# A change to a kernel

A Trainium2 kernel in raw Bass. Each change is traced through the code before it is run; then its result is given, and at the end why.

## The inputs

From the reference program:

~~~python
D_MODEL = 1024
BATCH = 1
SEQ = 1024
DEPTH = 1
DEC_BATCH = 8
DEC_SEQ = 4
PAST_LEN = 8192
PAGE_SIZE = 128
DN_HEADS = 6
DN_DK = 64
DN_DV = 64
DN_QK = DN_HEADS * DN_DK
DN_WIDTH = DN_HEADS * DN_DV
CONV_W = 4
ML_HEADS = 6
ML_DK = 64
ML_DV = 64
ML_QK = ML_HEADS * ML_DK
ML_WIDTH = ML_HEADS * ML_DV
S5_WIDTH = D_MODEL - DN_WIDTH - ML_WIDTH
S5_GROUP = 16
S5_GROUPS = S5_WIDTH // S5_GROUP
S5_P = 64
N_MEM = 256
X_HEADS = 4
X_HD = 128
X_WIDTH = X_HEADS * X_HD
D_FF = 4 * D_MODEL
CHUNK = 64
EPS = 1e-6
IN_SIZES = (DN_QK, DN_QK, DN_WIDTH, DN_HEADS, DN_HEADS, DN_WIDTH,
            ML_QK, ML_QK, ML_WIDTH, ML_HEADS, ML_HEADS, ML_WIDTH, S5_WIDTH)
P_IN = 2 * DN_QK + 2 * DN_WIDTH + 2 * DN_HEADS + 2 * ML_QK + 2 * ML_WIDTH + 2 * ML_HEADS + S5_WIDTH
CONV_CH = 2 * DN_QK + DN_WIDTH
kernel_name = 'hybrid_deltanet_mlstm_s5_decoder_step'
~~~

The reference program's inputs, by name, type and shape:

~~~text
x_prompt: float32 [1, 1024, 1024]
x_sample: float32 [8, 4, 1024]
mem_prompt: float32 [1, 256, 1024]
state_dn_conv: float32 [1, 8, 3, 1152]
state_dn_s: float32 [1, 8, 6, 64, 64]
state_ml_c: float32 [1, 8, 6, 64, 64]
state_ml_n: float32 [1, 8, 6, 64]
state_ml_m: float32 [1, 8, 6]
state_ssm_re: float32 [1, 8, 16, 64]
state_ssm_im: float32 [1, 8, 16, 64]
cache_mem_k: float32 [1, 8, 256, 4, 128]
cache_mem_v: float32 [1, 8, 256, 4, 128]
norm_mix: float32 [1, 1024]
w_in: float32 [1, 1024, 3352]
dn_conv_w: float32 [1, 4, 1152]
dn_a_log: float32 [1, 6]
dn_dt_bias: float32 [1, 6]
dn_norm: float32 [1, 64]
ml_i_bias: float32 [1, 6]
ml_f_bias: float32 [1, 6]
ml_norm: float32 [1, 64]
s5_lam_re: float32 [1, 16, 64]
s5_lam_im: float32 [1, 16, 64]
s5_log_dt: float32 [1, 16]
s5_b_re: float32 [1, 16, 64, 16]
s5_b_im: float32 [1, 16, 64, 16]
s5_c_re: float32 [1, 16, 16, 64]
s5_c_im: float32 [1, 16, 16, 64]
s5_d: float32 [1, 16, 16]
s5_w_glu: float32 [1, 256, 256]
s5_b_glu: float32 [1, 256]
w_out: float32 [1, 1024, 1024]
norm_x: float32 [1, 1024]
norm_mem: float32 [1, 1024]
w_xq: float32 [1, 1024, 512]
w_xk: float32 [1, 1024, 512]
w_xv: float32 [1, 1024, 512]
w_xo: float32 [1, 512, 1024]
norm_ff: float32 [1, 1024]
w_ff1: float32 [1, 1024, 4096]
w_ff2: float32 [1, 4096, 1024]
norm_final: float32 [1024]
~~~

## The kernel

This version passes the check below. Parts that the changes do not touch are left out, as marked.

~~~python
from contextlib import ExitStack
import numpy as np
import concourse.bass as bass
from concourse import mybir
F32 = mybir.dt.float32
ALU = mybir.AluOpType
ACT = mybir.ActivationFunctionType
AX = mybir.AxisListType
P = 128
D = 1024
KT = D // P
SEQ, DB, DS = 1024, 8, 4
T = SEQ + DB * DS
NB, BW = 3, T // 3
# ... lines 15 to 21 left out
CONV = 9
EXT = SEQ + 3 + DB * (DS + 3)
# ... lines 24 to 46 left out
for _name, _w in (("ident", 128), ("ones", 128), ("heads", 128), ("rowsel", 5 * 3 * 128), ("colsel", 2 * 2 * 9),
# ... lines 48 to 53 left out
        self.eng, self.sem, self.n, self.reg, self.per = eng, sem, 0, None, 0
    def value(self):
        return self.n if self.reg is None else self.reg * self.per + self.n
    def __call__(self, ins, wait=True):
# ... lines 58 to 68 left out
def blk(b):
    return slice(b * BW, (b + 1) * BW)
# ... lines 71 to 77 left out
def build(nc, t, o, upto=9):
    ctx = ExitStack()
    with ctx:
# ... lines 81 to 87 left out
        def sem(name):
            if name not in sems:
                sems[name] = nc.alloc_semaphore(name=name)
            return sems[name]
# ... lines 92 to 103 left out
        feat = sb("feat", [P, 17 + CONV, T])
        u = feat[:, 0:2, :]
        zml = feat[:, 2:14, :]
        qkv = feat[:, 14:14 + CONV, :]
        zg = feat[:, 14 + CONV:17 + CONV, :]
        rows = sb("rows", [P, 2, T])
# ... lines 110 to 113 left out
        acc = sb("acc", [P, EXT])
        ps = [ctx.enter_context(nc.psum_tensor(f"ps{i}", [P, 512], F32)) for i in range(8)]
        ident, ones, heads = (cst[:, k * 128:(k + 1) * 128] for k in range(3))
        def pcol(name, k=0, n=1):
            return par[:, PC[name] + k:PC[name] + k + n]
        xv = regA[:, :].rearrange("p (k t) -> p k t", k=KT)
        hv = regH[:, :].rearrange("p (k t) -> p k t", k=KT)
        ring = [regW[:, s * KT * P:(s + 1) * KT * P] for s in range(3)]
        class Carve:
            def __init__(self, reg):
                self.reg, self.at = reg, 0
            def __call__(self, cols):
                self.at += cols
                assert self.at <= self.reg.shape[1], self.at
                return self.reg[:, self.at - cols:self.at]
# ... lines 129 to 161 left out
        with nc.Block() as block:
            @block.sync
            def _(sp_):
                sp_.dma_start(par[:, :], t["par"]).then_inc(sem("par_in"), 16)
                sp_.dma_start(cst[:, :], t["cst"][:, 0:384]).then_inc(sem("cst_in"), 16)
                for b in range(NB):
                    sp_.dma_start(xv[:, :, blk(b)], t["xT"][:, :, blk(b)]).then_inc(sem(f"x{b}"), 16)
                for n in range(3):
                    sp_.dma_start(ring[n], t["w_in"][n]).then_inc(sem(f"w{n}"), 16)
                with sp_.Fori(0, L1) as i:
# ... lines 172 to 174 left out
                with sp_.Fori(0, L2 + 1) as i:
# ... lines 176 to 189 left out
            def _(pool):
# ... lines 191 to 213 left out
                with pool.Fori(1, ST) as s:
                    products(s)
            @block.tensor
            def _(pe):
# ... lines 218 to 227 left out
                for b in range(NB):
                    pe.wait_ge(sem("sumsq_ready"), (b + 1) * KT)
                    pe.matmul(ps[5 + b][:, 0:BW], ones, acc[:, blk(b)], start=True, stop=True).then_inc(sem("sumsq_ps"), 1)
# ... lines 231 to 266 left out
                def turn(n, loads, s, half, norm, third, i=0):
# ... lines 268 to 275 left out
                    if norm:
# ... lines 277 to 284 left out
                with pe.Fori(1, L1) as i:
                    turn(i * 3 + 3, i + 2, i, i // 4, True, True, i)
                with pe.Fori(0, L2) as i:
# ... lines 288 to 294 left out
            def _(act):
                step = Steps(act, sem("act_step"))
                act.wait_ge(sem("par_in"), 16)
                for b in range(NB):
                    act.wait_ge(sem(f"x{b}"), 16)
                    for k in range(KT):
# ... lines 301 to 303 left out
                        act.activation(ext[:, 3 + (n % 2) * BW:3 + (n % 2 + 1) * BW], xv[:, k, blk(b)], ACT.Square)\
# ... lines 305 to 340 left out
                def silu(j):
                    act.wait_ge(sem("conv_ready"), j + 1)
                    alone(act, j, sem("par_in"), 16)
                    act.activation(qkv[:, j, 0:SEQ], acc[:, 0:SEQ], ACT.Silu).then_inc(sem("silu_ready"), 1)
                    act.activation(by_seq(qkv[:, j, SEQ:T]), by_seq(acc[:, SEQ + 3:SEQ + 3 + DB * 7], 7)[:, :, 0:DS],
# ... lines 346 to 351 left out
                def qk_turn(i, n, z):
# ... lines 353 to 360 left out
                    for b in range(NB):
                        act.wait_ge(sem("l2_ps"), i * NB + (b + 1))
                        act.activation(acc[:, blk(b)], ps[6 + b % 2][:, 0:BW], ACT.Sqrt,
# ... lines 364 to 377 left out
                with act.Fori(1, L1) as i:
                    qk_turn(i, i * 3 + 3, i * 2)
                with act.Fori(0, L2) as i:
# ... lines 381 to 398 left out
            def _(dve):
                step = Steps(dve, sem("dve_step"))
                for b in range(NB):
                    for k in range(KT):
# ... lines 403 to 405 left out
                        if k == 0:
                            dve.tensor_copy(acc[:, blk(b)], sq).then_inc(sem("sumsq_ready"), 1)
                        else:
                            dve.tensor_tensor(acc[:, blk(b)], acc[:, blk(b)], sq, ALU.add).then_inc(sem("sumsq_ready"), 1)
                        dve.wait_ge(sem("sumsq_ready"), n + 1)
                for b in range(NB):
                    dve.wait_ge(sem("root_ready"), b + 1)
                    step(dve.reciprocal(qkv[:, 0, blk(b)], qkv[:, 1, blk(b)]))
                    for k in range(KT):
                        dve.scalar_tensor_tensor(hv[:, k, blk(b)], xv[:, k, blk(b)], pcol("mix", k), qkv[:, 0, blk(b)],
# ... lines 416 to 425 left out
                step(dve.tensor_scalar(S(KR), S(TH), 0.15915494309189535, ROUND, ALU.mult, ALU.add))
                step(dve.tensor_scalar(S(KR), S(KR), ROUND, None, ALU.subtract))
                for part in (TWO_PI_HI, TWO_PI_MID, TWO_PI_LO):
                    step(dve.scalar_tensor_tensor(S(TH), S(KR), -part, S(TH), ALU.mult, ALU.add))
                step(dve.tensor_scalar(S(SIN), S(TH), PI, -PI, ALU.min, ALU.max))
                step(dve.scalar_tensor_tensor(S(COS), S(SIN), -1.0, S(SIN), ALU.mult, ALU.min))
                dve.tensor_scalar(S(COS), S(COS), HALF_PI, None, ALU.add).then_inc(sem("s5_angle"), 1)
# ... lines 433 to 435 left out
                step(dve.tensor_scalar(S(X1), S(X1), 1.0, None, ALU.subtract))
                tt2(S(X3), lr, lr, ALU.mult)
                tt2(S(X4), li, li, ALU.mult)
                tt2(S(X3), S(X3), S(X4), ALU.add)
# ... lines 440 to 442 left out
                tt2(S(X3), S(X3), S(X4), ALU.add)
# ... lines 444 to 446 left out
                tt2(S(X3), S(X3), S(X4), ALU.subtract)
# ... lines 448 to 452 left out
                for z in (1, 2, 4):
# ... lines 454 to 460 left out
                    tt2(FL[:, 0, :, z + 1:2 * z + 1], q1, q2, ALU.subtract)
                    tt2(q1, ar, zi, ALU.mult)
                    tt2(q2, ai, zr, ALU.mult)
                    tt2(FL[:, 1, :, z + 1:2 * z + 1], q1, q2, ALU.add)
                step(dve.memset(small[:, 0:1], 64.0 * EPS))
                step(dve.memset(small[:, 1:2], 64.0))
                def s5_tables(s):
# ... lines 468 to 474 left out
                    step(dve.scalar_tensor_tensor(bsc[:, 0:128], br, cr, t1[:, 0:128], ALU.mult, ALU.subtract))
                    dve.scalar_tensor_tensor(bsc[:, 128:256], bi, cr, t2[:, 0:128], ALU.mult, ALU.add)\
# ... lines 477 to 480 left out
                    while z < SEQ:
# ... lines 482 to 484 left out
                        step(dve.scalar_tensor_tensor(Fr[:, z + 1:2 * z + 1], Fr[:, 1:z + 1], zr, Gr[:, 0:z],
                                                      ALU.mult, ALU.subtract), wait=False)
                        step(dve.scalar_tensor_tensor(Fi[:, z + 1:2 * z + 1], Fi[:, 1:z + 1], zr, Gi[:, 0:z],
                                                      ALU.mult, ALU.add))
# ... lines 489 to 492 left out
                def s5_rotate(s, b):
# ... lines 494 to 498 left out
                    step(dve.tensor_tensor(Gr[:, blk(b)], t1, t2, ALU.add))
# ... lines 500 to 502 left out
                    step(dve.tensor_tensor(Gi[:, blk(b)], t1, t2, ALU.subtract))
                def s5_scan(s):
                    mag = sp[:, MAG, s].unsqueeze(1)
                    step(dve.tensor_scalar(rdec, resets[:, :], mag, None, ALU.mult), wait=False)
                    for c, g in ((0, Gr), (1, Gi)):
                        at0 = by_seq(g[:, SEQ:T])[:, :, 0:1]
                        step(dve.scalar_tensor_tensor(at0, h0[:, c, s, :].unsqueeze(2), mag, at0, ALU.mult, ALU.add))
                    for c, g in ((0, Gr), (1, Gi)):
                        step(dve.tensor_tensor_scan(g[:, 0:SEQ], mag.to_broadcast([P, SEQ]), g[:, 0:SEQ], 0.0,
                                                    ALU.mult, ALU.add))
                    step(dve.tensor_tensor_scan(Gr[:, SEQ:T], rdec, Gr[:, SEQ:T], 0.0, ALU.mult, ALU.add))
                    dve.tensor_tensor_scan(Gi[:, SEQ:T], rdec, Gi[:, SEQ:T], 0.0, ALU.mult, ALU.add)\
                       .then_inc(sem("g_ready"), 1)
                    dve.wait_ge(sem("g_ready"), s + 1)
                def s5_states(s):
                    for b in range(NB):
# ... lines 519 to 526 left out
                        step(dve.tensor_tensor(hr[b % 2], t1, pt1, ALU.subtract))
                        dve.scalar_tensor_tensor(hn[b % 2], t2, -1.0, pt2, ALU.mult, ALU.subtract)\
# ... lines 529 to 534 left out
                def s5_outputs(s, half):
                    for b in range(NB):
                        dve.wait_ge(sem("y_ps"), s * NB + (b + 1))
                        dve.scalar_tensor_tensor(u[:, half, blk(b)], u[:, half, blk(b)], par[:, PC["dsel"]:PC["dsel"] + ST][:, s].unsqueeze(1),
                                                 ps[5][:, 0:BW], ALU.mult, ALU.add).then_inc(sem("y_used"), 1)
                def conv(j):
# ... lines 541 to 550 left out
                    step(dve.tensor_scalar(acc[:, 0:CO], ext[:, 0:CO], w[0], None, ALU.mult))
                    for k in range(1, 4):
                        ins = dve.scalar_tensor_tensor(acc[:, 0:CO], ext[:, k:k + CO], w[k], acc[:, 0:CO], ALU.mult, ALU.add)
# ... lines 554 to 558 left out
                def l2(i):
                    dve.wait_ge(sem("silu_ready"), i * 2 + 2)
                    for b in range(NB):
                        dve.wait_ge(sem("l2_root"), i * NB + (b + 1))
                        step(dve.reciprocal(acc[:, blk(b)], acc[:, blk(b)]))
                        step(dve.tensor_tensor(qkv[:, i, blk(b)], qkv[:, i, blk(b)], acc[:, blk(b)], ALU.mult))
                def turn(j, s, half, half_before, n, norm):
# ... lines 566 to 571 left out
                    if norm:
# ... lines 573 to 581 left out
                with dve.Fori(1, 3) as i:
# ... lines 583 to 587 left out
                with dve.Fori(3, L1) as i:
# ... lines 589 to 591 left out
                with dve.Fori(0, L2) as i:
# ... lines 593 to 605 left out
                step(dve.tensor_tensor(w1, w1, w2, ALU.add))
                step(dve.tensor_scalar(w1, w1, small[0:6, 3:4], None, ALU.mult))
                step(dve.memset(rows[:, 0, :], 0.0))
                step(dve.tensor_tensor_scan(rows[0:6, 0, 0:SEQ], chunk0, w1[:, 0:SEQ], 0.0, ALU.mult, ALU.add))
                dve.tensor_tensor_scan(rows[0:6, 0, SEQ:T], resets[0:6, :], w1[:, SEQ:T], 0.0, ALU.mult, ALU.add)\
                   .then_inc(sem("r_dve"), 1)
                dve.wait_ge(sem("r_act"), 6)
                step(dve.scalar_tensor_tensor(w1, w1, 0.0, w2, ALU.min, ALU.subtract))
                step(dve.tensor_tensor_scan(w2[:, 0:SEQ], chunk0, w1[:, 0:SEQ], 0.0, ALU.mult, ALU.add))
                step(dve.tensor_tensor_scan(w2[:, SEQ:T], resets[0:6, :], w1[:, SEQ:T], 0.0, ALU.mult, ALU.add))
# ... lines 616 to 620 left out
                step(dve.tensor_tensor_scan(M5[0:6, 2, :], M5[0:6, 0, :], M5[0:6, 1, :], 0.0, ALU.add, ALU.max))
# ... lines 622 to 624 left out
                step(dve.tensor_tensor_scan(rows[0:6, 1, 0:SEQ], w1[:, 0:SEQ], w3[:, 0:SEQ], 0.0, ALU.add, ALU.max))
                step(dve.tensor_tensor(w3, w3, w2, ALU.subtract))
                step(dve.tensor_scalar(rows[32:38, 1, :], w3, -2.0794415416798357, None, ALU.add))
                step(dve.tensor_tensor(w1, w2, rows[0:6, 1, :], ALU.subtract))
# ... lines 629 to 631 left out
                step(dve.tensor_tensor(w2[:, 0:SEQ - CW].rearrange("p (c t) -> p c t", t=CW),
                                       w1[:, CW:SEQ].rearrange("p (c t) -> p c t", t=CW),
                                       before.to_broadcast([6, NC - 1, CW]), ALU.add))
                step(dve.tensor_copy(rows[96:102, 0, CW:SEQ], w2[:, 0:SEQ - CW]))
                step(dve.tensor_tensor(by_seq(w2[:, SEQ:T]), by_seq(w1[:, SEQ:T]),
                                       m5[2][:, :, 0:1].to_broadcast([6, DB, DS]), ALU.add))
# ... lines 638 to 666 left out
        E2 = Carve(acc)
# ... lines 668 to 702 left out
        def go(eng, parts, between, step=None):
# ... lines 704 to 713 left out
            with eng.Fori(1, PT) as it:
# ... lines 715 to 720 left out
            with eng.Fori(PT, PT + STN) as it:
# ... lines 722 to 726 left out
        with nc.Block() as block:
            @block.sync
            def _(q):
# ... lines 730 to 742 left out
                with q.Fori(0, STN - 1) as m:
# ... lines 744 to 1007 left out
            def _(dve):
# ... lines 1009 to 1014 left out
                def fD(ch):
# ... lines 1016 to 1023 left out
                    dve.tensor_tensor(ein[:, 3:6].unsqueeze(2), wide(ps[3])[:, :, w - 1:w], g.unsqueeze(2), ALU.subtract)\
                        .then_inc(sem("ein1"), 1)
                    dve.wait_ge(sem("ein1"), c + 1)
                    step(dve.tensor_tensor(tD[:, :, 0:w], wide(ps[3], 0, w), per_pair(g, w), ALU.subtract))
                    dve.scalar_tensor_tensor(tD[:, :, 0:w], tD[:, :, 0:w], 0.0, causal[:, :, 0:w], ALU.min, ALU.add)\
# ... lines 1029 to 1055 left out
                    dve.tensor_tensor(Sol[v], Sol[v], eye3, ALU.add).then_inc(sem(f"S{v}"), 1)
                def L(chs, k):
                    for ch in chs:
                        v = ch.v
                        dve.wait_ge(sem(f"Sp{v}"), ch.level(lambda n: n - 1, k))
                        dve.tensor_tensor(Sol[v], full(ps[v]), Sol[v], ALU.add).then_inc(sem(f"S{v}"), 1)
                        dve.wait_ge(sem(f"S{v}"), ch.level(lambda n: n, k + 1))
                def fM(ch):
# ... lines 1064 to 1066 left out
                    dve.tensor_tensor(ein[:, 6:9].unsqueeze(2), wide(ps[4])[:, :, w - 1:w], cj.unsqueeze(2), ALU.add)\
                        .then_inc(sem("ein2"), 1)
                    step(dve.tensor_tensor(tL[:, :, 0:w], wide(ps[4], 0, w), per_pair(cj, w), ALU.add))
                    dve.scalar_tensor_tensor(tL[:, :, 0:w], tL[:, :, 0:w], 0.0, causal[:, :, 0:w], ALU.min, ALU.add)\
# ... lines 1071 to 1081 left out
                def rM(ch):
# ... lines 1083 to 1087 left out
                    for s, bank in ((st_c[ch.sv], ps[5]), (st_n[ch.sv], ps[6])):
                        for p in range(NP):
                            ins = dve.scalar_tensor_tensor(s[:, p, :], s[:, p, :], wI[:, p, w - 1:w], bank[:, p * P:(p + 1) * P],
                                                           ALU.mult, ALU.add)
# ... lines 1092 to 1097 left out
                def rD(ch):
# ... lines 1099 to 1101 left out
                    for p in range(NP):
                        ins = dve.scalar_tensor_tensor(s[:, p, :], s[:, p, :], eG[v][:, p, w - 1:w], ps[v][:, p * P:(p + 1) * P],
                                                       ALU.mult, ALU.add)
# ... lines 1105 to 1108 left out
                    dve.wait_ge(sem("b_step"), step.value())
                    dve.wait_ge(sem("state_dn"), c + 1)
                def between():
                    dve.wait_ge(sem("zeroed"), 15)
                go(dve, {"W": lambda ch: None, "fD": fD, "fM": fM, "L": L, "rM": rM, "rD": rD}, between, step)
        if upto < 3:
            return
        clear_semaphores()
        sumr, root = rows[:, 0, :], rows[:, 1, :]
        ring4 = ring + [ext[:, 0:KT * P]]
        memv = zml[:, 6:9, :].rearrange("p k t -> p (k t)")[:, 0:KT * NMEM].rearrange("p (k t) -> p k t", k=KT)
        wk = [regH[:, n * KT * P:(n + 1) * KT * P] for n in range(XH)]
        wv = regH[:, 4096:8192].rearrange("p (k n) -> p k n", k=KT)
        mkT = qkv[:, 7, 0:XH * NMEM].rearrange("p (h m) -> p h m", h=XH)
        mv = qkv[:, 8, 0:2 * XH * XD].rearrange("p (m n) -> p m n", m=2)
        qT, oT = zml[:, 0:4, :], zml[:, 4:8, :]
        prob, probT, qfix = zml[:, 8, 0:1024], zml[:, 9, 0:1024], zml[:, 10, 0:512].rearrange("p (h t) -> p h t", h=XH)
        qm = acc[:, 0:1024].rearrange("p (b h t) -> p b h t", b=DB, h=XH)
        stat = small[:, 4:16].rearrange("p (n h) -> p n h", n=3)
        kc, vc = [qkv[:, 3 + k, 0:1024] for k in range(2)], [qkv[:, 5 + k, 0:1024] for k in range(2)]
        relus = feat[:, 3 * KT, :]
        feat_r, regH_r = rounded("feat", [P, 17 + CONV, T]), rounded("regH", [P, KT, T])
        regW_r, ext_r, rows_r = rounded("regW", [P, 3 * KT * P]), rounded("ext", [P, EXT]), rounded("rows", [P, 2, T])
        h_hi, h_lo = feat_r[:, 0:KT, :], regH_r[:, :, :]
        hid_hi, hid_lo, hid = feat_r[:, KT:2 * KT, :], feat_r[:, 2 * KT:3 * KT, :], feat[:, 2 * KT:3 * KT, :]
        w_hi = [rows_r[:, k, 0:KT * P] for k in range(2)]
        w_lo = [regW_r[:, k * KT * P:(k + 1) * KT * P] for k in range(3)] + [ext_r[:, 0:KT * P]]
        mixed = [qkv[:, k, :] for k in range(3)] + [zml[:, k, :] for k in range(3)] + [u[:, k, :] for k in range(2)]
# ... lines 1137 to 1142 stand in the diff
                  "sc_s sc_max sc_exp sc_p sc_tp sc_t sc_o sc_out y_out relu k_done v_done inv_at inv_sc mem_out h_hi h_lo w_hi w_lo squared hid_lo").split():
            sem(n)
        with nc.Block() as block:
            @block.sync
            def _(q):
                q.dma_start(memv, t["memT"]).then_inc(sem("mem_in"), 16)
                for n in range(XH):
                    q.dma_start(wk[n], t["w_xk"][n]).then_inc(sem("wk_in"), 16)
                q.dma_start(regH[:, 4096:8192], t["w_xv"][0]).then_inc(sem("wv_in"), 16)
                q.dma_start(acc[:, 0:512].rearrange("p (n c) -> p n c", n=2), t["w_glu"].rearrange("n p c -> p n c"))\
                    .then_inc(sem("glu_w"), 16)
                q.dma_start(xv, t["xT"]).then_inc(sem("xr_in"), 16)
                def load(n, k, name, idx, w=KT * P, wait=True):
                    if wait:
                        q.wait_ge(sem("gg"), (n - 4) * 3 + (3 * k + 3))
                    q.dma_start(ring4[k][:, 0:w], t[name][idx]).then_inc(sem(f"r{k}"), 16)
                for n in range(KT):
                    load(n - n % 4, n % 4, "w_out", n, wait=n >= 4)
                for n in range(XH):
                    load(N_Q, n, "w_xq", n)
                for n in range(KT):
                    load(N_O + n - n % 4, n % 4, "w_xo", n, w=XH * P)
                with q.Fori(0, 4) as g:
                    for name, at in (("w_ff1", 0), ("w_ff2", 8)):
                        with q.Fori(0, 2) as j:
                            for k in range(4):
                                load(g * 16 + j * 4 + (N_F + at), k, name, g * 8 + j * 4 + k)
                for b in range(NB):
                    q.wait_ge(sem("n_h"), (2 * NB + b + 1) * KT)
                    q.dma_start(o["yT"][:, :, blk(b)], hv[:, :, blk(b)]).then_inc(sem("y_out"), 16)
                q.wait_ge(sem("y_out"), 48)
            @block.gpsimd
            def _(pool):
                pool.wait_ge(sem("mk_out"), XH)
                pool.dma_start(o["mkT"], mkT).then_inc(sem("mem_out"), 16)
                pool.wait_ge(sem("mv_out"), 2)
                pool.dma_start(o["mv"], mv).then_inc(sem("mem_out"), 16)
                pool.wait_ge(sem("glu_done"), 6)
                for b in range(DB):
                    if b >= 2:
                        pool.wait_ge(sem("k_done"), b - 1)
                    pool.dma_start(kc[b % 2], t["ck"][:, b, :]).then_inc(sem(f"kc{b % 2}"), 16)
                    if b < 2:
                        pool.dma_start(vc[b % 2], t["cv"][:, b, :]).then_inc(sem(f"vc{b % 2}"), 16)
                for b in range(2, DB):
# ... lines 1188 to 1196 stand in the diff
                        pool.wait_ge(sem("w_hi"), m * 4 + (k + 1))
                        pool.tensor_tensor(w_lo[k], ring4[k], w_hi[k % 2], ALU.subtract).then_inc(sem("w_lo"), 1)
            @block.tensor
            def _(pe):
                pe.wait_ge(sem("m_sum"), KT)
                pe.matmul(ps[5][:, 0:NMEM], ones, sumr[:, 0:NMEM], start=True, stop=True).then_inc(sem("m_ps"), 1)
                def mix_sums(j):
                    pe.wait_ge(sem("mix_sq"), j + 1)
                    for b in range(NB):
                        i = j * NB + b
                        if i >= 2:
                            pe.wait_ge(sem("mix_v"), i - 1)
                        pe.matmul(ps[6 + i % 2][:, 0:BW], heads, qkv[:, 3 + j % 2, blk(b)], start=True, stop=True)\
                          .then_inc(sem("mix_ps"), 1)
                mix_sums(0)
                mix_sums(1)
                pe.wait_ge(sem("m_h"), KT)
                pe.wait_ge(sem("wk_in"), 16 * XH)
                for n in range(XH):
                    for k in range(KT):
                        ins = pe.matmul(ps[n // 2][:, (n % 2) * NMEM:(n % 2 + 1) * NMEM], wk[n][:, k * P:(k + 1) * P], memv[:, k, :],
                                        start=(k == 0), stop=(k == KT - 1))
                    if n % 2:
                        ins.then_inc(sem("mk_ps"), 1)
                mix_sums(2)
                pe.wait_ge(sem("wv_in"), 16)
                for m in range(2):
# ... lines 1224 to 1231 left out
                for n in range(2):
                    for b in range(NB):
                        i = n * NB + b
                        if i >= 2:
                            pe.wait_ge(sem("glu_sig"), i - 1)
                        if i < 2:
                            pe.wait_ge(sem("mv_out"), 2)
                        for k in range(2):
                            ins = pe.matmul(ps[3 + i % 2][:, 0:BW], acc[:, n * 256 + k * P:n * 256 + (k + 1) * P], u[:, k, blk(b)],
                                            start=(k == 0), stop=(k == 1))
                        ins.then_inc(sem("glu_ps"), 1)
                def gemm(n, slot, loads, rhs, kt=KT, first=False, blocks=False):
                    pe.wait_ge(sem(f"r{slot}"), loads * 16)
                    for b in range(NB):
                        if not first:
                            pe.wait_ge(sem("ge"), n * 3 + (b - 2))
                        if blocks:
                            pe.wait_ge(sem("n_h"), (b + 1) * KT)
                        for k in range(kt):
                            ins = pe.matmul(ps[b][:, 0:BW], ring4[slot][:, k * P:(k + 1) * P], rhs(k, b),
                                            start=(k == 0), stop=(k == kt - 1))
                        ins.then_inc(sem("gg"), 1)
                pe.wait_ge(sem("mix_done"), 6)
                pe.wait_ge(sem("glu_done"), 6)
                pe.wait_ge(sem("mk_out"), XH)
                for n in range(KT):
                    gemm(n, n % 4, n // 4 + 1, lambda k, b: mixed[k][:, blk(b)], first=n == 0)
                def norm(r):
                    for b in range(NB):
                        pe.wait_ge(sem("n_sum"), (r * KT + KT - 1) * NB + b + 1)
# ... lines 1262 to 1268 stand in the diff
                def scores(i):
                    pe.wait_ge(sem("qfix_ready"), i + 1)
                    for h in range(XH):
                        ins = pe.matmul(ps[h // 2][:, (h % 2) * NMEM:(h % 2 + 1) * NMEM], qfix[:, h, :], mkT[:, h, :], start=True, stop=True)
                    ins.then_inc(sem("at_s"), 1)
                def weighted(i):
                    pe.wait_ge(sem("at_p"), i + 1)
                    for h in range(XH):
                        for m in range(2):
                            ins = pe.transpose(ps[2 + h // 2][:, (h % 2) * 256 + m * P:(h % 2) * 256 + (m + 1) * P],
                                               prob[:, h * NMEM + m * P:h * NMEM + (m + 1) * P], ident)
                    ins.then_inc(sem("at_tp"), 1)
                    pe.wait_ge(sem("at_t"), i * 2 + 2)
                    for h in range(XH):
                        for m in range(2):
                            ins = pe.matmul(ps[4][:, h * P:(h + 1) * P], mv[:, m, h * XD:(h + 1) * XD],
                                            probT[:, h * 256 + m * P:h * 256 + (m + 1) * P], start=(m == 0), stop=(m == 1))
                    ins.then_inc(sem("at_o"), 1)
                pe.wait_ge(sem("ge"), N_O * 3)
                scores(0)
                weighted(0)
                with pe.Fori(1, SEQ // P) as i:
                    pe.wait_ge(sem("at_exp"), i * XH)
                    scores(i)
                    pe.wait_ge(sem("at_out"), i * 1)
                    weighted(i)
                pe.wait_ge(sem("qm_ready"), DB)
# ... lines 1296 to 1311 left out
                for b in range(DB):
                    pe.wait_ge(sem(f"vc{b % 2}"), 16 * (b // 2 + 1))
                    for h in range(XH):
                        for m in range(2):
                            at = (h * 2 + m) * 32 + b * DS
                            ins = pe.matmul(ps[4][:, h * 32 + b * DS:h * 32 + (b + 1) * DS],
                                            vc[b % 2][:, m * 512 + h * XD:m * 512 + (h + 1) * XD], probT[:, at:at + DS],
# ... lines 1319 to 1324 left out
                norm(1)
                def gemm_split(n, slot, rhs_hi, rhs_lo):
                    pe.wait_ge(sem("w_lo"), n - (N_F - 1))
                    for b in range(NB):
                        pe.wait_ge(sem("ge"), n * 3 + (b - 2))
# ... lines 1330 to 1336 left out
                with pe.Fori(0, 4) as g:
                    with pe.Fori(0, 2) as j:
                        for k4 in range(4):
                            gemm_split(g * 16 + j * 4 + (N_F + k4), k4, lambda k, b: h_hi[:, k, blk(b)], lambda k, b: h_lo[:, k, blk(b)])
                    with pe.Fori(0, 2) as j:
                        pe.wait_ge(sem("hid_lo"), g * 24 + 24)
                        for k4 in range(4):
                            gemm_split(g * 16 + j * 4 + (N_F + 8 + k4), k4, lambda k, b: hid_hi[:, k, blk(b)], lambda k, b: hid_lo[:, k, blk(b)])
                norm(2)
            @block.scalar
            def _(act):
# ... lines 1348 to 1386 left out
                def norm(r, ready):
                    for k in range(KT):
                        act.wait_ge(sem("ge"), ready(k))
                        for b in range(NB):
                            n = (r * KT + k) * NB + b
                            if n >= 3:
                                act.wait_ge(sem("n_sum"), n - 2)
                            act.activation(acc[:, blk(b)], xv[:, k, blk(b)], ACT.Square).then_inc(sem("n_sq"), 1)
                    for b in range(NB):
                        act.wait_ge(sem("n_ps"), r * NB + b + 1)
                        act.activation(root[:, blk(b)], ps[6 + b % 2][:, 0:BW], ACT.Sqrt, bias=pcol("eps"), scale=1.0 / D)\
                           .then_inc(sem("n_root"), 1)
                def evac(n, b, dst):
                    act.wait_ge(sem("gg"), n * 3 + (b + 1))
                    act.activation(dst, ps[b][:, 0:BW], ACT.Copy).then_inc(sem("ge"), 1)
                def evac_relu(n, b, squares, at):
                    act.wait_ge(sem("gg"), n * 3 + (b + 1))
                    if b > 0:
                        act.wait_ge(sem("relu"), squares + b)
                    act.activation(relus[:, blk(b)], ps[b][:, 0:BW], ACT.Relu).then_inc(sem("ge"), 1)
                    act.wait_ge(sem("ge"), n * 3 + (b + 1))
                    act.activation(hid[:, at, blk(b)], relus[:, blk(b)], ACT.Square).then_inc(sem("squared"), 1)
                    act.wait_ge(sem("squared"), squares + (b + 1))
                    act.activation(hid_hi[:, at, blk(b)], hid[:, at, blk(b)], ACT.Copy).then_inc(sem("relu"), 1)
                act.wait_ge(sem("glu_done"), 6)
                norm(0, lambda k: (N_OUT + k + 1) * 3)
# ... lines 1413 to 1415 left out
                act.wait_ge(sem("ge"), N_O * 3)
# ... lines 1417 to 1432 left out
                    for h in range(2):
                        act.activation(probT[:, h * 512:(h + 1) * 512], ps[2 + h][:, :], ACT.Copy).then_inc(sem("at_t"), 1)
                    act.wait_ge(sem("at_o"), i + 1)
                    alone(act, i, sem("mem_in"), 16)
                    act.activation(oT[:, :, bass.ts(i, P)], ps[4][:, :].rearrange("p (h t) -> p h t", h=XH), ACT.Copy)\
                       .then_inc(sem("at_out"), 1)
                tile(0)
                with act.Fori(1, SEQ // P) as i:
                    tile(i)
                act.wait_ge(sem("sc_max"), 1)
                for h in range(XH):
                    act.activation(prob[0:32, h * NMEM:(h + 1) * NMEM], ps[h][0:32, 0:NMEM], ACT.Exp,
                                   bias=stat[0:32, 0, h:h + 1], scale=SCALE, accum_out=stat[0:32, 1, h:h + 1]).then_inc(sem("sc_exp"), 1)
                act.wait_ge(sem("sc_tp"), 1)
                act.activation(probT[:, 0:256], ps[5][:, 0:256], ACT.Copy).then_inc(sem("sc_t"), 1)
                act.wait_ge(sem("v_done"), DB)
                act.activation(oT[:, :, SEQ:T], ps[4][:, 0:XH * 32].rearrange("p (h t) -> p h t", h=XH), ACT.Copy)\
                   .then_inc(sem("sc_out"), 1)
                norm(1, lambda k: (N_O + k + 1) * 3)
                for b in range(NB):
                    for k in range(KT):
                        act.wait_ge(sem("n_h"), (NB + b) * KT + k + 1)
                        act.activation(h_hi[:, k, blk(b)], hv[:, k, blk(b)], ACT.Copy).then_inc(sem("h_hi"), 1)
                with act.Fori(0, 4) as g:
                    with act.Fori(0, 2) as j:
                        act.wait_ge(sem("ge"), g * 48 + N_F * 3)
                        for k in range(4):
# ... lines 1460 to 1466 stand in the diff
                for k in range(KT):
                    dve.wait_ge(sem("m_sq"), k + 1)
                    sq = root[:, (k % 2) * NMEM:(k % 2 + 1) * NMEM]
                    if k == 0:
                        dve.tensor_copy(sumr[:, 0:NMEM], sq).then_inc(sem("m_sum"), 1)
                    else:
                        dve.tensor_tensor(sumr[:, 0:NMEM], sumr[:, 0:NMEM], sq, ALU.add).then_inc(sem("m_sum"), 1)
                    dve.wait_ge(sem("m_sum"), k + 1)
                dve.wait_ge(sem("m_root"), 1)
                step(dve.reciprocal(root[:, 768:768 + NMEM], root[:, 512:512 + NMEM]))
                for k in range(KT):
                    dve.scalar_tensor_tensor(memv[:, k, :], memv[:, k, :], pcol("mem", k), root[:, 768:768 + NMEM], ALU.mult, ALU.mult)\
                       .then_inc(sem("m_h"), 1)
                for j in range(6):
                    for b in range(NB):
                        i = j * NB + b
                        v = qkv[:, 5 + j % 2, blk(b)]
                        dve.wait_ge(sem("mix_ps"), i + 1)
                        pss = ps[6 + i % 2][:, 0:BW]
                        if j < 3:
                            dve.tensor_scalar(v, pss, 1.0 / HD, EPS, ALU.mult, ALU.add).then_inc(sem("mix_v"), 1)
                        else:
                            if b == 0:
                                dve.wait_ge(sem("t_step"), j - 2)
                            step(dve.scalar_tensor_tensor(v, pss, 1.0 / HD, zml[:, j, blk(b)], ALU.mult, ALU.add))
                            dve.tensor_scalar(v, v, 1e-34, None, ALU.max).then_inc(sem("mix_v"), 1)
                    for b in range(NB):
                        i = j * NB + b
                        v = qkv[:, 5 + j % 2, blk(b)]
                        dve.wait_ge(sem("mix_root"), i + 1)
                        step(dve.reciprocal(v, v))
                        x_ = mixed[j][:, blk(b)]
                        step(dve.scalar_tensor_tensor(x_, x_, pcol("dn" if j < 3 else "ml"), v, ALU.mult, ALU.mult), wait=b == 2)
                for j in range(6):
                    dve.wait_ge(sem("mix_gate"), j + 1)
                    g = zg[:, j, :] if j < 3 else zml[:, 6 + j, :]
                    dve.tensor_tensor(mixed[j], mixed[j], g, ALU.mult).then_inc(sem("mix_done"), 1)
                dve.wait_ge(sem("glu_sig"), 6)
                for n in range(2):
                    for b in range(NB):
                        dve.tensor_tensor(u[:, n, blk(b)], u[:, n, blk(b)], qkv[:, 3 + n, blk(b)], ALU.mult).then_inc(sem("glu_done"), 1)
                dve.wait_ge(sem("xr_in"), 16)
                def residual(n, b, dst):
                    dve.wait_ge(sem("gg"), n * 3 + (b + 1))
                    dve.tensor_tensor(dst, ps[b][:, 0:BW], dst, ALU.add).then_inc(sem("ge"), 1)
                def add_squares(r, k):
                    for b in range(NB):
# ... lines 1514 to 1523 stand in the diff
                        dve.wait_ge(sem("n_root"), r * NB + b + 1)
                        step(dve.reciprocal(root[:, blk(b)], root[:, blk(b)]))
                        for k in range(KT):
                            dve.scalar_tensor_tensor(hv[:, k, blk(b)], xv[:, k, blk(b)], pcol(name, k), root[:, blk(b)],
                                                     ALU.mult, ALU.mult).then_inc(sem("n_h"), 1)
                        if r == 1:
                            for k in range(KT):
                                dve.wait_ge(sem("h_hi"), b * KT + k + 1)
                                dve.tensor_tensor(h_lo[:, k, blk(b)], hv[:, k, blk(b)], h_hi[:, k, blk(b)], ALU.subtract)\
                                   .then_inc(sem("h_lo"), 1)
                for n in range(KT):
                    for b in range(NB):
                        residual(n, b, xv[:, n, blk(b)])
                    if n > 0:
                        add_squares(0, n - 1)
                dve.wait_ge(sem("ge"), N_Q * 3)
                dve.wait_ge(sem("mv_ps"), 2)
                norm(0, "x")
                dve.wait_ge(sem("ge"), N_O * 3)
                def finish(r, s_inv, s_p, vi, vp, exp_sem, vexp):
                    dve.wait_ge(sem(exp_sem), vexp)
                    dve.reciprocal(stat[r, 2, :], stat[r, 1, :]).then_inc(sem(s_inv), 1)
                    dve.wait_ge(sem(s_inv), vi)
                    p = prob[r, :].rearrange("p (h m) -> p h m", h=XH)
                    dve.tensor_tensor(p, p, stat[r, 2, :].unsqueeze(2).to_broadcast([r.stop, XH, NMEM]), ALU.mult)\
                       .then_inc(sem(s_p), 1)
                    dve.wait_ge(sem(s_p), vp)
                def tile(i):
                    r = slice(0, P)
                    dve.wait_ge(sem("at_s"), i + 1)
                    for k in range(2):
                        src = ps[k][:, :].rearrange("p (h m) -> p h m", h=2)
                        step(dve.tensor_reduce(stat[:, 0, 2 * k:2 * k + 2], src, AX.X, ALU.max), wait=k == 1)
                    dve.tensor_scalar(stat[:, 0, :], stat[:, 0, :], -SCALE, None, ALU.mult).then_inc(sem("at_max"), 1)
                    finish(r, "inv_at", "at_p", i + 1, i + 1, "at_exp", i * XH + XH)
                n0 = step.n
                tile(0)
                per = step.n - n0
                with dve.Fori(1, SEQ // P) as i:
                    step.loop(i, per, 1)
                    tile(i)
                step.done(SEQ // P - 1, 1)
                dve.memset(acc[:, 0:1024], 0.0).then_inc(sem("qm_zero"), 1)
                dve.wait_ge(sem("qm_zero"), 1)
                for b in range(DB):
                    dve.tensor_copy(qm[:, b, :, b * DS:(b + 1) * DS], qT[:, :, SEQ + b * DS:SEQ + (b + 1) * DS]).then_inc(sem("qm_ready"), 1)
                dve.wait_ge(sem("k_done"), DB)
                for h in range(XH):
                    step(dve.tensor_reduce(stat[0:32, 0, h:h + 1], ps[h][0:32, 0:NMEM], AX.X, ALU.max), wait=h == XH - 1)
                dve.tensor_scalar(stat[0:32, 0, :], stat[0:32, 0, :], -SCALE, None, ALU.mult).then_inc(sem("sc_max"), 1)
                finish(slice(0, 32), "inv_sc", "sc_p", 1, 1, "sc_exp", XH)
                for n in range(KT):
                    for b in range(NB):
                        residual(N_O + n, b, xv[:, n, blk(b)])
                    if n > 0:
# ... lines 1579 to 1599 stand in the diff
    def put(name, a):
        a = np.asarray(a, np.float32).reshape(a.shape[0], -1)
        c[:a.shape[0], CC[name]:CC[name] + a.shape[1]] = a
    half = np.arange(P) // 64
    place = np.arange(P) % 64
    put("ident", np.eye(P))
    put("ones", np.ones((P, P)))
    same = (half[:, None] == half[None, :]).astype(np.float32)
    put("heads", same)
    sel = np.zeros((P, 5, 3, P), np.float32)
    for q, (base, _) in enumerate(ROWS):
        for p in range(3):
            for m in range(P):
                sel[base + 2 * p + half[m], q, p, m] = 1
    put("rowsel", sel)
    col = np.zeros((P, 2, 2, 9), np.float32)
    for h in range(2):
        for q, (base, tile) in enumerate(COLS):
            for p in range(3):
                col[base + 2 * p + h, h, tile, q * 3 + p] = 1
    put("colsel", col)
    put("causal", np.broadcast_to(np.where(place[:, None] > np.arange(64)[None, :], -BIG, 0.0)[:, None, :], (P, 3, 64)))
    off = np.zeros((P, 6, 3, P), np.float32)
    for n in range(6):
        b = 1 << n
        r, q = place[:, None], place[None, :]
        m = same * (r // (2 * b) == q // (2 * b)) * (r % (2 * b) < b) * (q % (2 * b) >= b)
        off[:, n] = -m[:, None, :]
# ... lines 1628 to 1630 left out
    cmask = np.ones((H, SEQ), np.float32)
    cmask[:, ::CW] = 0
    resets = np.ones((P, DB * DS), np.float32)
    resets[:, ::DS] = 0
    return c, cmask, resets
def lay_out(x):
# ... lines 1637 to 1641 left out
    def feat(v, n):
# ... lines 1643 to 1674 left out
    def put(name, v, rows=slice(0, P)):
        v = v.reshape(v.shape[0], -1)
        par[rows, PC[name]:PC[name] + v.shape[1]] = v
    for n, k in (("mix", "norm_mix"), ("x", "norm_x"), ("ff", "norm_ff"), ("mem", "norm_mem")):
        put(n, feat(x[k][0], KT))
    put("final", feat(x["norm_final"], KT))
# ... lines 1681 to 1683 left out
    d = np.ones((ST, P), f)
# ... lines 1685 to 1688 left out
    put("glu", feat(x["s5_b_glu"][0], 2))
    put("lr", feat(x["s5_lam_re"][0].reshape(-1), ST))
    put("li", feat(x["s5_lam_im"][0].reshape(-1), ST))
# ... lines 1692 to 1698 left out
    put("one", np.ones((P, 1), f))
# ... lines 1700 to 1702 left out
    for s in range(ST):
        for g in range(2):
            at = 32 * (s % 4) + 16 * g
            r = slice(64 * g, 64 * g + 64)
            for k, (nb, ncc) in enumerate((("s5_b_re", "s5_c_re"), ("s5_b_im", "s5_c_im"))):
                b[s, r, k, at:at + 16] = x[nb][0, 2 * s + g]
                c[s, r, k, at:at + 16] = x[ncc][0, 2 * s + g].T
# ... lines 1710 to 1763 left out
~~~

## The check

Each version is built for the chip and then run in the instruction-level simulator with its race detector on. The run must end, and the outputs must be finite and agree with the reference within bounds. A version can fail by a data race, a semaphore race, a deadlock, NaN or inf, wrong values, a read of memory that it has not written, or a refusal by the build. The simulator fills memory that was never written with NaN and refuses most reads of bytes that still belong to an earlier tile.

## Change 1, to the kernel above

~~~diff
--- before.py
+++ after.py
@@ -1137,6 +1137,8 @@
         SCALE = float(XD) ** -0.5
         N_OUT, N_Q, N_O, N_F = 0, KT, KT + XH, 2 * KT + XH
         NT = N_F + 2 * FT
+        def sums(r):
+            return feat[:, 0, :] if r == 2 else sumr
         for n in ("xr_in mem_in wk_in wv_in m_sq m_sum m_ps m_root m_h mix_sq mix_ps mix_root mix_v mix_done mix_gate mix_n "
                   "gelu glu_w glu_ps glu_sig glu_done mk_ps mk_out mv_ps mv_out r0 r1 r2 r3 gg ge n_sq n_sum n_ps n_root n_h "
                   "v_step t_step qfix_ready at_s at_max at_exp at_p at_tp at_t at_o at_out qm_zero qm_ready kc0 kc1 vc0 vc1 "
@@ -1188,9 +1190,12 @@
                     pool.wait_ge(sem("v_done"), b - 1)
                     pool.dma_start(vc[b % 2], t["cv"][:, b, :]).then_inc(sem(f"vc{b % 2}"), 16)
                 pool.wait_ge(sem("mem_out"), 32)
-                pool.wait_ge(sem("n_h"), 2 * NB * KT)
                 with pool.Fori(0, 4 * 4) as m:
                     for k in range(4):
+                        if k == 0:
+                            pool.wait_ge(sem("n_ps"), 2 * NB)
+                        elif k == 1:
+                            pool.wait_ge(sem("n_h"), 2 * NB * KT)
                         pool.wait_ge(sem(f"r{k}"), m * 16 + 16 * 6)
                         pool.wait_ge(sem("gg"), m * 12 + (N_F + k - 1) * 3)
                         pool.tensor_tensor(w_hi[k % 2], ring4[k], ones[:, 0:1].to_broadcast([P, KT * P]), ALU.mult).then_inc(sem("w_hi"), 1)
@@ -1262,7 +1267,7 @@
                         i = r * NB + b
                         if b >= 2:
                             pe.wait_ge(sem("n_root"), i - 1)
-                        pe.matmul(ps[6 + b % 2][:, 0:BW], ones, sumr[:, blk(b)], start=True, stop=True).then_inc(sem("n_ps"), 1)
+                        pe.matmul(ps[6 + b % 2][:, 0:BW], ones, sums(r)[:, blk(b)], start=True, stop=True).then_inc(sem("n_ps"), 1)
                 norm(0)
                 for n in range(XH):
                     gemm(N_Q + n, n, 3, lambda k, b: hv[:, k, blk(b)], blocks=n == 0)
@@ -1460,7 +1465,7 @@
                             for b in range(NB):
                                 n = g * 16 + j * 4 + (N_F + k)
                                 evac_relu(n, b, g * 24 + j * 12 + k * 3, j * 4 + k)
-                norm(2, lambda k: NT * 3)
+                norm(2, lambda k: (NT - KT + k + 1) * 3)
             @block.vector
             def _(dve):
                 step = Steps(dve, sem("v_step"))
@@ -1514,10 +1519,10 @@
                         n = (r * KT + k) * NB + b
                         dve.wait_ge(sem("n_sq"), n + 1)
                         if k == 0:
-                            dve.tensor_copy(sumr[:, blk(b)], acc[:, blk(b)]).then_inc(sem("n_sum"), 1)
+                            dve.tensor_copy(sums(r)[:, blk(b)], acc[:, blk(b)]).then_inc(sem("n_sum"), 1)
                         else:
                             dve.wait_ge(sem("n_sum"), n - 2)
-                            dve.tensor_tensor(sumr[:, blk(b)], sumr[:, blk(b)], acc[:, blk(b)], ALU.add).then_inc(sem("n_sum"), 1)
+                            dve.tensor_tensor(sums(r)[:, blk(b)], sums(r)[:, blk(b)], acc[:, blk(b)], ALU.add).then_inc(sem("n_sum"), 1)
                 def norm(r, name):
                     add_squares(r, KT - 1)
                     for b in range(NB):
@@ -1579,21 +1584,28 @@
                         add_squares(1, n - 1)
                 dve.wait_ge(sem("ge"), N_F * 3)
                 norm(1, "ff")
-                with dve.Fori(0, 4) as g:
+                def split_hidden(g):
                     with dve.Fori(0, 2) as j:
                         for k in range(4):
                             for b in range(NB):
-                                dve.wait_ge(sem("relu"), g * 24 + j * 12 + (k * 3 + b + 1))
+                                dve.wait_ge(sem("relu"), j * 12 + (g * 24 + k * 3 + b + 1))
                                 at = j * 4 + k
-                                dve.tensor_tensor(hid_lo[:, at, blk(b)], hid[:, at, blk(b)], hid_hi[:, at, blk(b)], ALU.subtract).then_inc(sem("hid_lo"), 1)
+                                dve.tensor_tensor(hid_lo[:, at, blk(b)], hid[:, at, blk(b)], hid_hi[:, at, blk(b)], ALU.subtract)\
+                                   .then_inc(sem("hid_lo"), 1)
+                with dve.Fori(0, 3) as g:
+                    split_hidden(g)
                     with dve.Fori(0, 2) as j:
                         dve.wait_ge(sem("ge"), g * 48 + (N_F + 8) * 3)
                         for k in range(4):
                             for b in range(NB):
                                 residual(g * 16 + j * 4 + (N_F + 8 + k), b, xv[:, j * 4 + k, blk(b)])
-                dve.wait_ge(sem("ge"), NT * 3)
-                for k in range(KT - 1):
-                    add_squares(2, k)
+                split_hidden(3)
+                dve.wait_ge(sem("ge"), (NT - KT) * 3)
+                for n in range(KT):
+                    for b in range(NB):
+                        residual(NT - KT + n, b, xv[:, n, blk(b)])
+                    if n > 0:
+                        add_squares(2, n - 1)
                 norm(2, "final")
 def constants():
     c = np.zeros((P, NCC), np.float32)
~~~

### Trace

1. The diff, hunk by hunk.
 - `sums(r)` is new: `feat[:, 0, :]` for r = 2, otherwise `sumr` (`rows[:, 0, :]`).
 - Pool: the single `n_h >= 48` wait ahead of the loop becomes `n_ps >= 6` at k = 0 and `n_h >= 48` at k = 1, inside `Fori`.
 - PE `norm`: the matmul's moving operand becomes `sums(r)`.
 - ACT: the `ge` value for `norm(2)` changes from NT*3 to `(NT - KT + k + 1) * 3`.
 - DVE `add_squares`: it writes and reads `sums(r)`.
 - DVE feed-forward: `g` runs 0..2 in the loop. The last group is unrolled, with `add_squares(2, n - 1)` interleaved, and the `ge >= NT*3` wait goes.

2. Memory map. `feat` has 26 planes of 1056 columns.
 - `h_hi` is planes 0..7, `hid_hi` 8..15, `hid`/`hid_lo` 16..23, and `relus` 24.
 - `w_hi[0]` is `rows[:, 0, 0:1024]`, over `sumr`. `w_hi[1]` is `rows[:, 1, 0:1024]`, over `root`.
 - So `sums(2)` lies on `h_hi[:, 0, :]`, a plane the first feed-forward matmuls read.

3. Constants. KT = 8, and D_FF = 4096 gives FT = 32, so NT = N_F + 64 and NT - KT = N_F + 56. Group g = 3 has its first-layer tiles at N_F+48..N_F+55 and its second-layer tiles at N_F+56..N_F+63. The unrolled range NT-KT+n is exactly that second layer. The old loop's wait at g = 3 was 144 + (N_F+8)*3 = (N_F+56)*3, the same as the new wait.

4. Pool at m = 0, k = 0: can `w_hi[0]` overwrite `sumr` while norm(1) needs it? PE raises `n_ps` once per block: 3 in norm(0), 3 in norm(1). The Trainium skill's TensorE page has matmuls completing in program order, so 6 means the last norm(1) read of `sumr` is finished. That matmul waited for `n_sum >= (8+7)*3+2+1 = 48`, so DVE's writes precede it too. After that, norm(1) reads `root`, `xv` and `hv`, never `sumr`.

5. Pool at k = 1 writes over `root`. `n_h >= 48` counts 24 of norm(0) and all 24 of norm(1), so the last DVE read of `root` has finished. At k = 2 and k = 3 the waits have already been issued in order on the same queue. On m = 1, a middle trip, and m = 15, the values are still 6 and 48. Norm(2) raises those counters only after PE's last gemm, which needs Pool's last `w_lo`. No later increment can satisfy these waits in place of the right one.

6. Slot reuse: at k = 0, `gg >= m*12 + (N_F-1)*3` covers tile N_F+4m-2, the former user of `w_hi[0]`. `r0 >= m*16+96` matches slot 0's loads: two `w_out`, one `w_xq`, two `w_xo`, then the first `w_ff1` makes six. The in-place `w_lo[0]` write follows `w_hi >= m*4+1`.

7. What did the earlier `n_h` wait also give PE? `w_lo >= 1` used to imply `n_h >= 48`; now the first `gemm_split` may pass that line before norm(1) ends. Its reads of `h_hi` and `h_lo` then need their own wait. Old `n_h >= 48` could never cover `h_lo` of block 2, which DVE writes after those `hv` increments. The version that passes must therefore hold a further wait for `h_lo`; lines 1330 to 1336 are left out. A wait for all 24 `h_lo`, or one per block, also covers `h_hi`, since each `h_lo` subtraction waits for its `h_hi`. The printed lines show no fault here, but this point rests on an unseen wait.

8. First write of `feat[:, 0, :]`: is any PE read of `h_hi` still open? `add_squares(2, 0)` runs after `residual(NT-KT+0)` and `residual(NT-KT+1)`, which wait for `gg` of tiles N_F+56 and N_F+57. All first-layer matmuls of g = 3 precede those on PE and are complete. The second layer reads planes 8..23 only. ACT's `h_hi` writes ended before DVE's `h_lo` subtractions. The bytes are free, and the k = 0 copy initialises all three blocks before any add.

9. Squares of norm(2), by hand.
 - k = 0: ACT waits for `ge >= (N_F+57)*3`, so three residuals of `xv[:, 0]` are finished. n = 48 waits for `n_sum >= 46`, so the old `acc` block 0 has been consumed.
 - k = 1, b = 0: n = 51, `n_sum >= 49`, met by DVE's copy for block 0.
 - k = 7: `ge >= NT*3`, and n = 69..71.

 DVE's add at n = 51 waits for 49, its own prior write to that block. ACT has left the `evac_relu` loop by then. Only DVE raises `ge` in this last stretch, in queue order.

10. Is there a cycle? DVE issues residuals of n = 1 before waiting for the squares of k = 0, which need only n = 0's residuals and earlier `n_sum`. PE needs prior `ge`, `hid_lo` and weights. At the end, `add_squares(2, 7)` waits for ACT, whose condition is all residuals, already issued. Nothing waits backwards.

11. The removed `ge >= NT*3` on DVE guarded the same-engine read of `xv[:, 7]` in norm(2). `add_squares(2, 7)` waits for `n_sq` up to 72, which ACT raises only after `ge >= NT*3`. The residual writes are therefore ordered before DVE's `hv` reads of `xv`. `hv` overwrites `h_lo`, whose first-layer readers finished in step 8.

12. `split_hidden(g)`: with g = 0..2 the wait is `j*12 + (g*24 + k*3 + b + 1)`, the same sum regrouped. With g = 3, `72 + ...` is a constant and j is the register; the last value is 12+72+9+2+1 = 96, all 96 `relu` increments. PE's `hid_lo >= g*24+24` reaches 96 through the unrolled call.

13. PE in norm(2) reads `sums(2)` after `n_sum >= 70+b`, written as F32 by DVE under that same name. ACT writes `root` only after `n_ps >= 7`, behind every gemm, so no `w_hi[1]` reader remains. Operands are F32 in SBUF of width 352, legal as before.

14. Weighing: every new alias is ordered. The riskiest new access is Pool's early `w_hi[0]` write over `sumr`, closed by `pool.wait_ge(sem("n_ps"), 2 * NB)`. The residual doubt is the unseen `h_lo` wait of step 7, which the old version already needed. The forecast is that the version will pass.

Verdict before the run: it passes the check (chance of passing: 90 in 100).

### Result

The version passed the check.

## Why change 1 passed

A near version failed with a data race:

~~~text
RaceCondition: Single-core race (core 0)
WRITE(rows) without proper synchronization with prior op READ(rows_r_6036) which is Pool instruction #576, but this WRITE is only synchronized with Pool instructions through #574.
Prior Instruction I-6293 :  PL TensorTensor wait:S[w_hi]>=R[Pool_tmp_6290] out=[dt.float32r@regW_r_6034_set+2048:[[3072, 128], [1, 1024]]] in=[dt.float32@regW_set+2048:[[3072, 128], [1, 1024]], dt.float32r@rows_r_6036_set:[[2112, 128], [1, 1024]]] op=AluOpType.subtract  update:S[w_lo]++1
Current Instruction I-9842 : DVE TensorCopy wait:S[n_sq]>=49 out=[dt.float32@rows_set:[[2112, 128], [1, 352]]] in=[dt.float32@acc_set:[[1083, 128], [1, 352]]]  update:S[n_sum]++1
~~~

From that version to this one:

~~~diff
--- before.py
+++ after.py
@@ -1138,4 +1138,6 @@
         N_OUT, N_Q, N_O, N_F = 0, KT, KT + XH, 2 * KT + XH
         NT = N_F + 2 * FT
+        def sums(r):
+            return feat[:, 0, :] if r == 2 else sumr
         for n in ("xr_in mem_in wk_in wv_in m_sq m_sum m_ps m_root m_h mix_sq mix_ps mix_root mix_v mix_done mix_gate mix_n "
                   "gelu glu_w glu_ps glu_sig glu_done mk_ps mk_out mv_ps mv_out r0 r1 r2 r3 gg ge n_sq n_sum n_ps n_root n_h "
@@ -1266,5 +1268,5 @@
                         if b >= 2:
                             pe.wait_ge(sem("n_root"), i - 1)
-                        pe.matmul(ps[6 + b % 2][:, 0:BW], ones, sumr[:, blk(b)], start=True, stop=True).then_inc(sem("n_ps"), 1)
+                        pe.matmul(ps[6 + b % 2][:, 0:BW], ones, sums(r)[:, blk(b)], start=True, stop=True).then_inc(sem("n_ps"), 1)
                 norm(0)
                 for n in range(XH):
@@ -1518,8 +1520,8 @@
                         dve.wait_ge(sem("n_sq"), n + 1)
                         if k == 0:
-                            dve.tensor_copy(sumr[:, blk(b)], acc[:, blk(b)]).then_inc(sem("n_sum"), 1)
+                            dve.tensor_copy(sums(r)[:, blk(b)], acc[:, blk(b)]).then_inc(sem("n_sum"), 1)
                         else:
                             dve.wait_ge(sem("n_sum"), n - 2)
-                            dve.tensor_tensor(sumr[:, blk(b)], sumr[:, blk(b)], acc[:, blk(b)], ALU.add).then_inc(sem("n_sum"), 1)
+                            dve.tensor_tensor(sums(r)[:, blk(b)], sums(r)[:, blk(b)], acc[:, blk(b)], ALU.add).then_inc(sem("n_sum"), 1)
                 def norm(r, name):
                     add_squares(r, KT - 1)
~~~

The easiest break is the early square sum. In the last group `add_squares(2, 0)` runs once DVE has waited for `gg` of tiles N_F+56 and N_F+57, while Pool is still splitting weights through `w_hi[0]`, which is `rows[:, 0, 0:1024]`, the bytes of `sumr`. PE's gemm for tile N_F+57 needs `w_lo` >= 58, so DVE is ordered only behind m = 14, k = 1. The k = 2 split, for tile N_F+58, is open.

The near version shows this. `TensorCopy` with `S[n_sq]>=49` is n = 48, block 0, writing `rows`. The prior Pool subtract at `regW_r` offset 2048 is k = 2 and reads `rows_r`. It is #576, and DVE is synchronized through #574: likely the k = 1 subtract, then k = 2's multiply and subtract. The trip m = 14 is likely; the message does not name it.

`return feat[:, 0, :] if r == 2 else sumr`, used by PE and DVE, keeps this right. That plane is `h_hi[:, 0, :]`, whose first-layer readers precede tile N_F+56 on PE, and the Trainium skill's TensorE page has matmuls complete in program order. The rule, from the message and code: inside one `Block`, with no barrier between, a write needs a wait that covers every earlier reader on another engine. The pass covers the simulator only; the chip is not run.

The trace in hindsight. The forecast was right. Step 8 decided it: the plane's readers are finished before the first copy, and the copy precedes every add. Steps 2 and 8 hold the facts that matter, but the trace did not ask what the sums would have met in `sumr`: Pool's `w_hi[0]` writes and reads of m = 14 and 15, and PE's reads of `w_hi[0]`. Step 11 lists the removed `ge >= NT*3` wait as a guard of `xv[:, 7]`; it does not say that the old place of the sums, after all the residuals and their `gg` waits, kept them behind Pool's splits. Step 14 ranked Pool's `n_ps` write as riskiest, while the near version failed on the sums. Step 7 rested on left-out lines; the clean run supports its inference of a further wait before `h_lo` is read, in the simulator only.

To carry over. When a change starts an accumulation before a loop has ended, list the other engines' uses of the accumulator's bytes that are still to come. Count which trip the remaining waits really cover.
